# A change to a kernel

A Trainium2 kernel in Tile. Each change is traced through the code before it is run; then its result is given, and at the end why.

## The inputs

From the reference program:

~~~python
D_MODEL = 1024
BATCH = 1
SEQ = 256
DEPTH = 2
DEC_BATCH = 8
DEC_SEQ = 1
PAST_LEN = 256
PAGE_SIZE = 128
HEAD_DIM = 64
MIX_WIDTH = D_MODEL
A_HEADS = (MIX_WIDTH // 2) // HEAD_DIM
A_WIDTH = A_HEADS * HEAD_DIM
B_WIDTH = MIX_WIDTH - A_WIDTH
B_GROUPS = 4
B_GROUP_DIM = B_WIDTH // B_GROUPS
CHUNK = 128
MOBA_BLOCK = 256
MOBA_TOPK = 3
ROPE_THETA = 500000.0
ROPE_DIMS = HEAD_DIM // 4
C_HEADS = (MIX_WIDTH // 2) // HEAD_DIM
C_WIDTH = C_HEADS * HEAD_DIM
D_WIDTH = MIX_WIDTH - C_WIDTH
POOL_WINDOWS = (2, 4, 8, 16)
POOL_GROUPS = len(POOL_WINDOWS)
POOL_GROUP_DIM = D_WIDTH // POOL_GROUPS
POOL_STATE = max(POOL_WINDOWS) - 1
Q_BLOCK = 128
D_FF = ((8 * D_MODEL // 3 + 255) // 256) * 256
CONV_W = 3
EPS = 1e-6
kernel_name = "moba_gmlp_stickbreaking_pool_convffn_step"
~~~

The reference program's inputs, by name, type and shape:

~~~text
x_prompt: float32 [1, 256, 1024]
x_sample: float32 [8, 1, 1024]
cache_l0_kv: float32 [20, 128, 2, 8, 64]
cache_l1_kv: float32 [20, 128, 2, 8, 64]
page_table: int32 [8, 2]
state_l1_pool: float32 [8, 15, 512]
state_ffn_conv: float32 [2, 8, 2, 2816]
l0_norm: float32 [1024]
l0_w_in: float32 [1024, 2560]
l0_sgu_gain: float32 [512]
l0_sgu_w: float32 [4, 128, 128]
l0_sgu_b: float32 [4, 128]
l0_w_out: float32 [1024, 1024]
l1_norm: float32 [1024]
l1_w_in: float32 [1024, 2048]
l1_pool_w: float32 [4, 128, 128]
l1_pool_scale: float32 [512]
l1_w_out: float32 [1024, 1024]
ffn_norm: float32 [2, 1024]
ffn_w_gate: float32 [2, 1024, 2816]
ffn_w_up: float32 [2, 1024, 2816]
ffn_conv_w: float32 [2, 3, 2816]
ffn_conv_b: float32 [2, 2816]
ffn_w_down: float32 [2, 2816, 1024]
final_norm: float32 [1024]
~~~

## The kernel

This version passes the check below.

~~~python
from contextlib import ExitStack
import numpy as np
import concourse.bass as bass
import concourse.tile as tile
from concourse import mybir
from concourse._compat import with_exitstack
F32 = mybir.dt.float32
F32R = mybir.dt.float32r
BF16 = mybir.dt.bfloat16
I32 = mybir.dt.int32
AF = mybir.ActivationFunctionType
ALU = mybir.AluOpType
AX = mybir.AxisListType
PSUM = bass.MemoryType.PSUM
P = 128
D = 1024
KD = D // P
SEQ = 256
NS = 8
T = SEQ + NS
HD = 64
NH = 8
PAST = 256
PAGE = 128
NPG = PAST // PAGE
NPHYS = 20
DFF = 2816
NF = DFF // P
EPS = 1e-6
MMB = 4
JN = 5
KQ = 5
PINM = 8
SQL = 2
XD = (1, 2, 4, 8)
WARM = 8
YD = ((0, 1), (1, 3), (3, 5), (5, 7), (7, 8))
SC0 = 9
SGL = 6
GG = 16
GM = 12
GV = 13.5
GN = 16.1
SQK = 5
STR = 7
SSO = 9.5
STP = 12
GT = 17
GA = 17.5
VP = 17
SAV = 18
AVS = 18.5
MSK = 4.5
KL = 0
VL = 9
SQ = 4
SMO = -0.5
VL1 = 4
SQ1 = 4.5
ZQ0 = 5
ZQ1 = 1
ZC = 1
PM = 13
ZSS = 4.75
ZSC = 6
ZSA = 13
ZSO = 14.75
NA = 4
NB_ = 0.5
NEG = -1e30
SCALE = HD ** -0.5
POOLW = (2, 4, 8, 16)
NST = 15
def _split_order(ms, ks, group):
    half = len(ks) // 2
    out = []
    head, rest = ms[:group], ms[group:]
    for part in (ks[:half], ks[half:]):
        for m in head:
            out += [(m, k) for k in part]
    for m in rest:
        out += [(m, k) for k in ks]
    return out
def _phases():
    k8 = list(range(KD))
    in0 = [(n, t) for n in ("q", "k", "bv", "bu", "v") for t in range(4)]
    q0 = [(m, k) for k in range(KQ) for m in in0[:4]] + [(m, k) for m in in0[:4] for k in range(KQ, KD)]
    in1 = [(n, t) for n in ("q", "k") for t in range(4)]
    in1 += [("u", t) for t in (3, 2, 1, 0)] + [("v", t) for t in range(4)]
    m8 = [("o", t) for t in range(8)]
    kb = [4, 5, 6, 7, 0, 1, 2, 3]
    ff = [(n, j) for j in range(NF) for n in ("g", "u")]
    kf = list(range(NF))
    ph = []
    for l, ins in enumerate((in0, in1)):
        ph.append((f"in{l}", _split_order(ins, k8, 4) if l else q0 + [(m, k) for m in in0[4:] for k in k8]))
        ph.append((f"out{l}", _split_order(m8, kb, 4)))
        ph.append((f"ff{l}", _split_order(ff, k8, 4)))
        ph.append((f"dn{l}", [(m, k) for m in m8 for k in kf]))
    return ph
_PHASES = _phases()
_NB = sum(len(o) for _, o in _PHASES)
C8 = 6
_CHUNKS = [8] * C8 + [16] * ((_NB - 8 * C8) // 16)
assert sum(_CHUNKS) == _NB
_COLS = {"in0": {"q": 0, "k": 4, "v": 8, "bu": 12, "bv": 16}, "in1": {"q": 0, "k": 4, "v": 8, "u": 12}}
def _pack_weights(w_in0, w_out0, w_in1, w_out1, gate, up, down):
    def blocks(w):
        kt, mt = w.shape[0] // P, w.shape[1] // P
        return w.reshape(kt, P, mt, P).transpose(2, 0, 1, 3).reshape(mt * kt, P, P), kt
    mats = {"in0": w_in0, "out0": w_out0, "in1": w_in1, "out1": w_out1}
    for l in range(2):
        mats[f"g{l}"], mats[f"u{l}"], mats[f"dn{l}"] = gate[l], up[l], down[l]
    base, kts, parts, n = {}, {}, [], 0
    for name, w in mats.items():
        b, kts[name] = blocks(w)
        base[name] = n
        parts.append(b)
        n += b.shape[0]
    allb = np.concatenate(parts)
    idx = []
    for ph, order in _PHASES:
        for (n_, t), k in order:
            if ph in _COLS:
                name, m = ph, _COLS[ph][n_] + t
            elif ph.startswith("ff"):
                name, m = n_ + ph[2], t
            else:
                name, m = ph, t
            idx.append(base[name] + m * kts[name] + k)
    out, o = [], 0
    for c in _CHUNKS:
        out.append(allb[np.array(idx[o:o + c])].transpose(1, 0, 2).reshape(-1))
        o += c
    return np.concatenate(out)
_VEC = {}
def _vec_layout():
    o = 0
    for n, w in (("n1", 8), ("f0", 8), ("f1", 8), ("fin", 8), ("sg", 4), ("ps", 4),
                 ("cw", 2 * 3 * NF), ("cb", 2 * NF), ("w00", 4), ("b00", 4)):
        _VEC[n] = (o, w)
        o += w
    return o
_NVEC = _vec_layout()
_CST = {}
def _consts():
    f = np.float32
    parts = []
    def add(name, a):
        full = np.zeros((P, a.shape[1]), f)
        full[: a.shape[0]] = a
        _CST[name] = (sum(x.shape[1] for x in parts), a.shape[1])
        parts.append(full)
    half = 8
    inv = (f(500000.0) ** (-(np.arange(half, dtype=f) * f(2.0) / f(16)))).astype(f)
    pos = np.concatenate([np.arange(SEQ), np.full(NS, PAST)]).astype(f)
    ang = (pos[None, :] * inv[:, None]).astype(f)
    c, s = np.cos(ang.astype(np.float64)).astype(f), np.sin(ang.astype(np.float64)).astype(f)
    C, S = np.ones((P, T), f), np.zeros((P, T), f)
    for b in (0, 64):
        C[b:b + 8], C[b + 8:b + 16] = c, c
        S[b:b + 8], S[b + 8:b + 16] = -s, s
    r = np.arange(P)
    global _ROPE
    _ROPE = np.ascontiguousarray(np.concatenate([C, S], 1))
    add("ident", np.eye(P, dtype=f))
    add("negU", -(r[:, None] >= r[None, :]).astype(f))
    add("m0", np.where(r[None, :] > r[:, None], f(NEG), f(0)).astype(f))
    add("m1", np.where(r[:, None] >= r[None, :], f(NEG), f(0)).astype(f))
    g32, h32 = r // 32, r % 32
    used = (h32 < 2 * NS)[:, None]
    ts = np.arange(4 * NS)[None, :]
    add("sm", (used & (g32[:, None] == ts // NS) & (h32[:, None] // 2 == ts % NS)).astype(f))
    add("hs", (used & (h32[:, None] % 2 == r[None, :] // HD)).astype(f))
    add("icnt", np.concatenate([np.tile((f(1) / np.minimum(np.arange(16) + 1, w).astype(f))[None, :], (P, 1)) for w in POOLW], 1))
    return np.ascontiguousarray(np.concatenate(parts, 1))
_CST_ARR = _consts()
_INS = [
    ("w", (_NB * P * P,)), ("x", (P, KD + KD * T)), ("vec", (P, _NVEC)), ("cst", _CST_ARR.shape), ("rope", (P, 2 * T)),
    ("kt0", (NPHYS, P, 512)), ("vp0", (NPHYS, P, 512)), ("kt1", (NPHYS, P, 512)), ("vp1", (NPHYS, P, 512)),
    ("cstate", (P, 2 * NF * 2 * NS)), ("pstate", (P, 4 * NS * NST)),
    ("sguw", (P, 512)), ("sgub", (P, 512)), ("poolw", (P, 512)),
]
_OUTS = [
    ("y", (KD, P, T)), ("k0", (P, 4, T)), ("v0", (P, 4, T)), ("bvn", (P, 4, NS)),
    ("k1", (P, 4, T)), ("v1", (P, 4, T)), ("poolp", (P, 4, NST)), ("pools", (P, 4, NS, NST)),
    ("cv0", (P, NF, 10)), ("cv1", (P, NF, 10)), ("cs0", (P, NF, NS)), ("cs1", (P, NF, NS)),
]
@with_exitstack
def tile_decoder_step(ctx: ExitStack, tc: tile.TileContext, a):
    nc = tc.nc
    v, s, g, pe = nc.vector, nc.scalar, nc.gpsimd, nc.tensor
    con = ctx.enter_context(tc.tile_pool(name="con", bufs=1))
    rawp = ctx.enter_context(tc.tile_pool(name="rawp", bufs=3))
    wsp = ctx.enter_context(tc.tile_pool(name="wsp", bufs=4))
    up = ctx.enter_context(tc.tile_pool(name="up", bufs=24))
    pp = ctx.enter_context(tc.tile_pool(name="pp", bufs=4))
    sm = ctx.enter_context(tc.tile_pool(name="sm", bufs=3))
    psm = ctx.enter_context(tc.tile_pool(name="psm", bufs=8, space=PSUM))
    def f4(name, shape=(P, 4, T), dt=F32):
        return up.tile(list(shape), dt, tag="u", name=name)
    def mv(name):
        return [f4(f"{name}_{x}", dt=F32R) for x in "hl"]
    def hl(tiles, k):
        return tiles[k // 4][0][:, k % 4, :], tiles[k // 4][1][:, k % 4, :]
    def at(name):
        return psm.tile([P, 512], F32, tag="at", name=name)
    XG = con.tile([P, KD + KD * T], F32, name="XG")
    GAIN = XG[:, :KD]
    X = XG[:, KD:].rearrange("p (m t) -> p m t", t=T)
    VEC = con.tile([P, _NVEC], F32, name="VEC")
    CST = con.tile([P, _CST_ARR.shape[1]], F32, name="CST")
    PT = con.tile([1, NS * NPG], I32, name="PT")
    CSTATE = con.tile([P, 2, NF, 2, NS], F32, name="CSTATE")
    C0 = con.tile([P, 2, NF, NS], F32, name="C0")
    PALL = con.tile([P, 4, NS, 16], F32, name="PALL")
    def vec(n):
        o, w = _VEC[n]
        return VEC[:, o:o + w]
    def cst(n):
        o, w = _CST[n]
        return CST[:, o:o + w]
    chunk_of, off = {}, 0
    coff = []
    for ci, c in enumerate(_CHUNKS):
        coff.append(off)
        for t in range(off // 8, (off + c) // 8):
            chunk_of[t] = ci
        off += c
    NT = _NB // 8
    raws, splits = {}, {}
    def raw(ci):
        if ci not in raws:
            n = _CHUNKS[ci] * P
            r = rawp.tile([P, n], F32, tag="raw", name=f"raw{ci}")
            o = coff[ci] * P * P
            src = a["w"][o:o + P * n].rearrange("(p f) -> p f", p=P)
            raws[ci] = r
            if ci == 0:
                return lambda c, e: nc.sync.dma_start(r[:, c * P:e * P], src[:, c * P:e * P])
            nc.sync.dma_start(r, src)
        return raws[ci]
    LOOK = 3
    pos = [0]
    def split(t):
        for tt in range(len(splits), min(t + (LOOK if pos[0] else 0), NT - 1) + 1):
            ci = chunk_of[tt]
            for c in range(ci, min(ci + 3, len(_CHUNKS))):
                raw(c)
            o = (tt * 8 - coff[ci]) * P
            src = raws[ci][:, o:o + 8 * P]
            h = wsp.tile([P, 8 * P], F32R, tag="wh", name=f"wh{tt}")
            l = wsp.tile([P, 8 * P], F32R, tag="wl", name=f"wl{tt}")
            splits[tt] = (h, l)
            if tt == 0:
                def piece(c, e, h=h, l=l, src=src):
                    c, e = c * P, e * P
                    tc.keep_in_program_order(v.tensor_copy(h[:, c:e], src[:, c:e]))
                    tc.keep_in_program_order(v.tensor_tensor(l[:, c:e], src[:, c:e], h[:, c:e].bitcast(F32), ALU.subtract))
                return piece
            s.activation(h, src, AF.Copy)
            v.tensor_tensor(l, src, h.bitcast(F32), ALU.subtract)
        return splits[t]
    def run(order, rhs, evac, hooks=None):
        hooks = sorted((hooks or {}).items())
        n = 0
        seen, left, ps = {}, {}, {}
        for m, k in order:
            left[m] = left.get(m, 0) + 1
        for m, k in order:
            i = pos[0]
            pos[0] += 1
            h, l = split(i // 8)
            c = (i % 8) * P
            if m not in ps:
                ps[m] = psm.tile([P, 512], F32, tag="at", name=f"mm{i}")
                first = True
            else:
                first = False
            left[m] -= 1
            o = ps[m][:, :T]
            xh, xl = rhs(m, k)
            pe.matmul(o, h[:, c:c + P], xh, start=first, stop=False)
            pe.matmul(o, h[:, c:c + P], xl, start=False, stop=False)
            pe.matmul(o, l[:, c:c + P], xh, start=False, stop=left[m] == 0)
            if left[m] == 0:
                evac(m, o)
            n += 1
            while hooks and n >= 8 * (hooks[0][0] + 1):
                for f in hooks.pop(0)[1]:
                    f()
    orders = dict(_PHASES)
    CS = f4("ropecs", (P, 2, T))
    xcut = [0] + [KD + e * T for e in XD]
    for b, e in zip(xcut, xcut[1:]):
        nc.scalar.dma_start(XG[:, b:e], a["x"][:, b:e])
    part = raw(0)
    part(0, 2)
    part(2, 4)
    part(4, 8)
    raw(1)
    raw(2)
    s.preload_act_table_set("natural_log_exp_and_others")
    warm = con.tile([P, 512], BF16, name="warm")
    v.memset(warm, 1.0)
    pw = at("warm")
    for i in range(WARM):
        tc.keep_in_program_order(pe.matmul(pw, warm[:, :P], warm, start=i == 0, stop=i == WARM - 1))
    def late(dst, src):
        tc.keep_in_program_order(nc.sync.dma_start(dst, src))
    ident = cst("ident")
    ones = con.tile([P, P], F32, name="ones")
    v.memset(ones, 1.0)
    nones = con.tile([P, P], F32, name="nones")
    v.memset(nones, -1.0)
    epst = con.tile([P, 1], F32, name="epst")
    v.memset(epst, EPS)
    def operand_tile(dst, m, src, gain, pin=False):
        h, l = dst[0][:, m % 4, :], dst[1][:, m % 4, :]
        i = s.activation(h, src, AF.Copy, scale=gain)
        j = v.scalar_tensor_tensor(l, src, gain, h.bitcast(F32), ALU.mult, ALU.subtract)
        if pin:
            tc.keep_in_program_order(i)
            tc.keep_in_program_order(j)
    class Norm:
        def __init__(self, name, two=False):
            self.name, self.two, self.last = name, two, []
            self.acc = None
        def add(self, m, pin=False):
            q = sm.tile([P, T], F32, tag="sq", name=f"sq_{self.name}{m}")
            i = s.activation(q, X[:, m, :], AF.Square)
            if pin:
                tc.keep_in_program_order(i)
            if m == KD - 1 and self.two:
                self.last.append(q)
            elif self.acc is None:
                self.acc = q
            elif m == 1:
                n = sm.tile([P, T], F32, tag="acc", name=f"acc_{self.name}", bufs=2)
                g.tensor_tensor(n, self.acc, q, ALU.add)
                self.acc = n
            else:
                g.tensor_tensor(self.acc, self.acc, q, ALU.add)
        def finish(self):
            return rstd_of([self.acc] + self.last, 1.0 / D, self.name)
    def rstd_of(parts, scale, name):
        p = at(f"ns_{name}")
        for i, x in enumerate(parts):
            pe.matmul(p[:, :T], ones, x, start=i == 0, stop=i == len(parts) - 1)
        R = sm.tile([P, T], F32, tag="R", name=f"R_{name}", bufs=2)
        s.activation(R, p[:, :T], AF.Ln, bias=epst, scale=scale)
        s.activation(R, R, AF.Exp, scale=-0.5)
        return R
    def halves(h, l, src):
        s.activation(h, src, AF.Copy)
        v.tensor_tensor(l, src, h.bitcast(F32), ALU.subtract)
    regs = []
    def page_list(cache, name):
        tiles, todo = [], []
        def load(i):
            if len(regs) <= i:
                regs.append(nc.sync.value_load(PT[0:1, i:i + 1], min_val=0, max_val=NPHYS - 1))
            if i % NPG == 0:
                tiles.append(f4(f"{name}_{i}", (P, NPG, 512)))
            late(tiles[i // NPG][:, i % NPG, :], cache[bass.ds(regs[i], 1), :, :].rearrange("o p f -> (o p) f"))
        return tiles, [lambda i=i: load(i) for i in range(NS * NPG)]
    def drip_of(todo, n):
        def f():
            for _ in range(min(n, len(todo))):
                todo.pop(0)()
        return f
    def sample_q(q4, name):
        qz = f4(f"qz_{name}", (P, 4, NS, 32))
        g.memset(qz, 0.0)
        flat = qz.rearrange("p t s c -> p t (s c)")
        for c in range(2):
            b = 64 * c
            v.tensor_copy(flat[b:b + 64, :, c::34], q4[b:b + 64, :, SEQ:T])
        return qz
    def sample_score(ps, qz, kt, seqs):
        for sq in seqs:
            for t in range(4):
                pe.matmul(ps[32 * t:32 * t + 32, :PAST].rearrange("p (g k) -> p g k", g=NPG), qz[:, t, sq, :],
                          kt[sq][:, :, t * P:(t + 1) * P], start=sq == 0, stop=sq == NS - 1, skip_group_check=True)
    def to_pz(src, fn):
        for pg in range(NPG):
            s.activation(PZ[:, pg, :, 0:NH].rearrange("p s (t c) -> p t s c", c=2),
                         src[:, pg * P:(pg + 1) * P].rearrange("p (t x) -> p t x", x=32)[:, :, :2 * NS].rearrange("p t (s c) -> p t s c", c=2), fn)
    def sample_av(msk, pz, vtiles, gr, name):
        pv = at(f"pv_{name}{gr}")
        for pg in range(NPG):
            for j in range(4):
                sq = 4 * gr + j
                mm = pe.matmul(pv[32 * j:32 * j + 32, :], pz[:, pg, sq, :], vtiles[sq][:, pg, :],
                               start=pg == 0, stop=pg == NPG - 1)
                if gr or pg or j:
                    tc.keep_in_program_order(mm)
        s.activation(msk[:, gr], pv, AF.Copy)
    def sample_av_of(st, pz, vtiles, gr, name):
        return lambda: sample_av(st["msk"], pz, vtiles, gr, name)
    def sample_out(msk, name):
        out = []
        for gr in range(2):
            po = at(f"po_{name}{gr}")
            for t in range(4):
                pe.transpose(po[:, 126 * t:126 * t + P], msk[:, gr, t * P:(t + 1) * P], ident)
            for c in range(2):
                out.append((64 * c, 4 * gr, po[64 * c:64 * c + 64, c::32].rearrange("p (t s) -> p t s", s=4)))
        return out
    PZ = con.tile([P, NPG, NS, 32], F32, name="PZ")
    g.memset(PZ, 0.0)
    def v_pair(vt, src, t, name):
        p = at(f"vtp_{name}{t}")
        for kb in range(2):
            pe.transpose(p[:, kb * P:(kb + 1) * P], src[:, kb * P:(kb + 1) * P], ident)
        s.activation(vt[:, :, t * P:(t + 1) * P], p[:, :2 * P].rearrange("p (b d) -> p b d", b=2), AF.Copy)
    def av(name, vt, w, cat):
        pavs = [at(f"pav{name}_{t}") for t in range(4)]
        for t, pav in enumerate(pavs):
            for hh in range(2):
                o, h = pav[64 * hh:64 * hh + 64, :SEQ], 2 * t + hh
                m1 = pe.matmul(o, vt[:, 0, h * HD:(h + 1) * HD], w[t][:, hh, :SEQ], start=True, stop=False)
                if h:
                    tc.keep_in_program_order(m1)
                tc.keep_in_program_order(pe.matmul(o[:, P:], vt[:, 1, h * HD:(h + 1) * HD], w[t][:, hh, SEQ:], start=False, stop=True))
        for t, pav in enumerate(pavs):
            halves(cat[0][:, t, :SEQ], cat[1][:, t, :SEQ], pav[:, :SEQ])
    def gelu_set():
        tc.keep_in_program_order(s.preload_act_table_set("gelu_apprx_tanh_and_others"))
    def lnexp():
        tc.keep_in_program_order(s.preload_act_table_set("natural_log_exp_and_others"))
    class Hooks(dict):
        def at(self, n, f, *args):
            self.setdefault(n, []).append(lambda: f(*args))
    def conv_prep(l):
        cw = vec("cw")
        w = lambda i: cw[:, (l * 3 + i) * NF:(l * 3 + i + 1) * NF].unsqueeze(2).to_broadcast([P, NF, NS])
        t = sm.tile([P, NF, NS], F32, tag="cprep", name=f"cprep{l}", bufs=1)
        g.tensor_tensor(C0[:, l], CSTATE[:, l, :, 0, :], w(0), ALU.mult)
        g.tensor_tensor(t, CSTATE[:, l, :, 1, :], w(1), ALU.mult)
        g.tensor_tensor(C0[:, l], C0[:, l], t, ALU.add)
        nc.sync.dma_start(a[f"cs{l}"], CSTATE[:, l, :, 1, :])
    def ffn(l, xg, R, down_evac, hooks=None):
        cw, cb = vec("cw"), vec("cb")
        wc = lambda i, j: cw[:, (l * 3 + i) * NF + j:(l * 3 + i) * NF + j + 1]
        cvo = sm.tile([P, NF, 10], F32, tag="cvo", name=f"cvo{l}", bufs=1)
        act = [mv(f"a{l}_{i}") for i in range((NF + 3) // 4)]
        xn = [mv(f"xn{l}{i}") for i in range(2)]
        gain = vec(f"f{l}")
        half = {}
        def normalise(m):
            z = sm.tile([P, T], F32, tag="rz", name=f"xr{l}{m}", bufs=2)
            g.tensor_tensor(z, X[:, m, :], R, ALU.mult)
            operand_tile(xn[m // 4], m, z, gain[:, m:m + 1])
        def evac(m, o):
            n, j = m
            if n == "g":
                wk = f4(f"wk{l}_{j}", (P, 2, T))
                C = wk[:, 0, :]
                if j < JN:
                    G = wk[:, 1, :]
                    v.tensor_tensor(G, o, R, ALU.mult)
                else:
                    G = o
                s.activation(C, G, AF.Identity, scale=wc(2, j), bias=cb[:, l * NF + j:l * NF + j + 1])
                v.scalar_tensor_tensor(C[:, 1:SEQ], G[:, 0:SEQ - 1], wc(1, j), C[:, 1:SEQ], ALU.mult, ALU.add)
                v.scalar_tensor_tensor(C[:, 2:SEQ], G[:, 0:SEQ - 2], wc(0, j), C[:, 2:SEQ], ALU.mult, ALU.add)
                v.tensor_tensor(C[:, SEQ:T], C[:, SEQ:T], C0[:, l, j, :], ALU.add)
                s.activation(cvo[:, j, :], G[:, SEQ - 2:T], AF.Copy)
                s.activation(C, C, AF.Gelu_apprx_tanh)
                half[j] = wk
            else:
                wk = half.pop(j)
                C, A = wk[:, 0, :], wk[:, 1, :]
                if j < JN:
                    v.tensor_tensor(A, o, R, ALU.mult)
                    g.tensor_tensor(A, A, C, ALU.mult)
                else:
                    v.tensor_tensor(A, o, C, ALU.mult)
                halves(*hl(act, j), A)
        hk = Hooks()
        for m in range(KD):
            hk.at(NA + NB_ * m, normalise, m)
        run(orders[f"ff{l}"], lambda m, k: hl(xg if m[1] < JN else xn, k), evac, hk)
        nc.sync.dma_start(a[f"cv{l}"], cvo)
        lnexp()
        run(orders[f"dn{l}"], lambda m, k: hl(act, k), down_evac, hooks)
    def residual(gain, name, operand=True):
        xg = [mv(f"xg_{name}{i}") for i in range(2)] if operand else None
        nrm = Norm(name, not operand)
        def evac(m, o):
            m = m[1]
            v.tensor_tensor(X[:, m, :], X[:, m, :], o, ALU.add)
            if operand:
                operand_tile(xg[m // 4], m, X[:, m, :], gain[:, m:m + 1])
            nrm.add(m)
            if not operand:
                s.activation(X[:, m, :], X[:, m, :], AF.Copy, scale=gain[:, m:m + 1])
        return xg, nrm, evac
    def pick(xg):
        return lambda m, k: hl(xg, k)
    def sub(ph, names):
        return [(m, k) for m, k in orders[ph] if m[0] in names]
    xg = [mv(f"xg_0{i}") for i in range(2)]
    nrm = Norm("n0", True)
    piece = split(0)
    pieces = [(0, 2), (2, 4), (4, 8)]
    for m in range(KD):
        if pieces:
            piece(*pieces.pop(0))
        operand_tile(xg[m // 4], m, X[:, m, :], GAIN[:, m:m + 1], pin=m < PINM)
        if m >= SQL:
            nrm.add(m - SQL, pin=m < PINM)
    for m in range(KD - SQL, KD):
        nrm.add(m)
    raw(3)
    late(CS, a["rope"].rearrange("p (c t) -> p c t", c=2))
    split(1)
    raw(4)
    late(VEC, a["vec"])
    late(PT, a["pt"])
    late(CST, a["cst"])
    R = nrm.finish()
    rope = f4("rope")
    v.tensor_tensor(rope[:, 0, :], CS[:, 0, :], R, ALU.mult)
    v.scalar_tensor_tensor(rope[:, 2, :], CS[:, 1, :], SCALE, R, ALU.mult, ALU.mult)
    v.tensor_tensor(rope[:, 1, :], CS[:, 1, :], R, ALU.mult)
    maskb0 = con.tile([P, 384], BF16, name="maskb0")
    maskb1 = con.tile([P, 384], BF16, name="maskb1")
    identb = con.tile([P, P], BF16, name="identb")
    def two(x):
        return x.rearrange("p (b k) -> p b k", k=P)[:, 0:3:2, :]
    def masks():
        tc.keep_in_program_order(v.tensor_copy(maskb0[:, 0:P], cst("m0")))
        v.tensor_copy(maskb0[:, SEQ:384], cst("m0"))
        v.tensor_copy(maskb1[:, 0:P], cst("m1"))
        v.tensor_copy(maskb1[:, SEQ:384], cst("m1"))
        v.tensor_copy(identb, ident)
    q4, k4, v4 = f4("q4"), f4("k4"), f4("v4")
    bv4, bu4 = f4("bv4"), f4("bu4")
    shuf = [(i ^ 8) if i < 16 else i for i in range(32)]
    def in0_evac(m, o):
        n, t = m
        if n in "qk":
            d = (q4 if n == "q" else k4)[:, t, :]
            z = sm.tile([P, T], F32, tag="rz", name=f"rz_{n}{t}", bufs=2)
            v.stream_shuffle(z, o, shuf)
            if n == "q":
                v.scalar_tensor_tensor(d, o, SCALE, rope[:, 0, :], ALU.mult, ALU.mult)
            else:
                v.tensor_tensor(d, o, rope[:, 0, :], ALU.mult)
            g.tensor_tensor(z, z, rope[:, 2 if n == "q" else 1, :], ALU.mult)
            v.tensor_tensor(d, d, z, ALU.add)
        else:
            v.tensor_tensor({"v": v4, "bv": bv4, "bu": bu4}[n][:, t, :], o, R, ALU.mult)
    ktiles, kload = page_list(a["kt0"], "K0")
    vtiles, vload = page_list(a["vp0"], "V0")
    st0 = {}
    vt = f4("vt0", (P, 2, 512))
    catA, catB = mv("catA0"), mv("catB0")
    def heads(t):
        return [(q4[b:b + 64, t, :], k4[b:b + 64, t, :]) for b in (0, 64)]
    def s_qk(t):
        pss, hd = [at(f"S0_{2 * t + i}") for i in range(4)], heads(t) + heads(t + 1)
        for ps in pss:
            pe.matmul(two(ps), identb, two(maskb0), start=True, stop=False, skip_group_check=True)
        for x in (0, 2):
            for ps, (qh, kh) in list(zip(pss, hd))[x:x + 2]:
                tc.keep_in_program_order(pe.matmul(ps[:, 0:P], qh[:, 0:P], kh[:, 0:P], start=False, stop=False, skip_group_check=True))
            for ps, (qh, kh) in list(zip(pss, hd))[x:x + 2]:
                tc.keep_in_program_order(pe.matmul(ps[:, P:384], qh[:, P:SEQ], kh[:, 0:SEQ], start=False, stop=True, skip_group_check=True))
        for i, ps in enumerate(pss):
            s_soft(2 * t + i, ps)
    def s_soft(h, ps):
        st = sm.tile([P, 4], F32, tag="st", name=f"st0_{h}")
        v.tensor_reduce(st[:, 0:1], ps[:, 0:P], AX.X, ALU.max, negate=True)
        v.tensor_reduce(st[:, 1:2], ps[:, P:384], AX.X, ALU.max, negate=True)
        pr = pp.tile([P, 384], F32, tag="p", name=f"p0_{h}")
        s.activation(pr[:, 0:P], ps[:, 0:P], AF.Exp, bias=st[:, 0:1], accum_out=st[:, 2:3])
        s.activation(pr[:, P:384], ps[:, P:384], AF.Exp, bias=st[:, 1:2], accum_out=st[:, 3:4])
        v.reciprocal(st[:, 2:4], st[:, 2:4])
        s.activation(pr[:, 0:P], pr[:, 0:P], AF.Copy, scale=st[:, 2:3])
        s.activation(pr[:, P:384], pr[:, P:384], AF.Copy, scale=st[:, 3:4])
        st0["p", h] = pr
    def s_tr(h):
        pr = st0.pop(("p", h))
        if h % 2 == 0:
            st0["pT", h // 2] = f4(f"pT0_{h // 2}", (P, 2, 384))
        pt = at(f"pt0_{h}")
        for i in range(3):
            pe.transpose(pt[:, i * P:(i + 1) * P], pr[:, i * P:(i + 1) * P], ident)
        s.activation(st0["pT", h // 2][:, h % 2, :], pt[:, :384], AF.Copy)
    def s_av():
        av("0", vt, [st0.pop(("pT", t)) for t in range(4)], catA)
    L1 = PAST + 1
    def sm_soft():
        own = sm.tile([P, 4, 32], F32, tag="own", name="own", bufs=1)
        g.memset(own, 0.0)
        for c in range(2):
            b = 64 * c
            v.tensor_tensor(own[b:b + 64, :, c:2 * NS:2], q4[b:b + 64, :, SEQ:T], k4[b:b + 64, :, SEQ:T], ALU.mult)
        pS = st0["sc"]
        for t in range(4):
            pe.matmul(pS[32 * t:32 * t + 32, PAST:L1], own[:, t, :], ones[:, 0:1], start=True, stop=True, skip_group_check=True)
        st = sm.tile([P, 2], F32, tag="sts", name="sts", bufs=1)
        v.tensor_reduce(st[:, 0:1], pS[:, :L1], AX.X, ALU.max, negate=True)
        pr = pp.tile([P, L1], F32, tag="p", name="psamp")
        s.activation(pr, pS[:, :L1], AF.Exp, bias=st[:, 0:1], accum_out=st[:, 1:2])
        v.reciprocal(st[:, 1:2], st[:, 1:2])
        v.tensor_scalar(pr, pr, st[:, 1:2], None, ALU.mult)
        ow = sm.tile([P, 4 * NS], F32, tag="ow", name="ow", bufs=1)
        v.tensor_scalar(ow, cst("sm"), pr[:, PAST:L1], None, ALU.mult)
        st0["ps"], st0["ow"] = pr, ow
    def sm_tr():
        pr = st0["ps"]
        pP = at("pP")
        for pg in range(NPG):
            pe.transpose(pP[:, pg * P:(pg + 1) * P], pr[:, pg * P:(pg + 1) * P], ident)
        to_pz(pP, AF.Copy)
        pO = at("pO")
        pe.matmul(pO[:, :4 * NS], cst("hs"), st0["ow"], start=True, stop=True)
        ob = sm.tile([P, 4, NS], F32, tag="ob", name="ob", bufs=1)
        s.activation(ob, pO[:, :4 * NS].rearrange("p (t s) -> p t s", s=NS), AF.Copy)
        st0["ob"] = ob
        st0["msk"] = f4("msk0", (P, 2, 512))
    def sm_out():
        osam = sm.tile([P, 4, NS], F32, tag="osam", name="osam", bufs=1)
        v.tensor_tensor(osam, st0["ob"], v4[:, :, SEQ:T], ALU.mult)
        for b, q, po in sample_out(st0["msk"], "l0"):
            o = osam[b:b + 64, :, q:q + 4]
            v.tensor_tensor(o, o, po, ALU.add)
        halves(catA[0][:, :, SEQ:T], catA[1][:, :, SEQ:T], osam)
    sguc = f4("sguc", (P, 2, 4, P))
    def sgu_load():
        late(sguc[:, 0], a["sguw"].rearrange("p (g t) -> p g t", t=P))
        late(sguc[:, 1], a["sgub"].rearrange("p (g t) -> p g t", t=P))
        tril = sm.tile([P, P], F32, tag="tril", name="tril", bufs=1)
        v.tensor_scalar(tril, cst("m0"), 0.0, None, ALU.is_lt)
        v.tensor_tensor(tril, tril, ident, ALU.add)
        g.tensor_tensor(sguc[:, 0], sguc[:, 0], tril.unsqueeze(1).to_broadcast([P, 4, P]), ALU.mult)
    def sum4(e, t4, name):
        acc = sm.tile([P, T], F32, tag="acc", name=name, bufs=2)
        e.tensor_tensor(acc, t4[:, 0, :], t4[:, 1, :], ALU.add)
        e.tensor_tensor(acc, acc, t4[:, 2, :], ALU.add)
        e.tensor_tensor(acc, acc, t4[:, 3, :], ALU.add)
        return acc
    SUM1, SUM2 = v, g
    def gm_mean():
        s.activation(bv4, bv4, AF.Gelu_apprx_tanh)
        st0["acc"] = sum4(SUM1, bv4, "bsum")
    def gm_var():
        pmu = at("pmu")
        pe.matmul(pmu[:, :T], ones, st0["acc"], start=True, stop=True)
        mu = sm.tile([P, T], F32, tag="sq", name="mu")
        s.activation(mu, pmu[:, :T], AF.Copy, scale=1.0 / 512)
        v.tensor_tensor(bv4, bv4, mu.unsqueeze(1).to_broadcast([P, 4, T]), ALU.subtract)
        sq4 = f4("sq4")
        s.activation(sq4, bv4, AF.Square)
        st0["acc"] = sum4(SUM2, sq4, "bsq")
    def gm_norm():
        lnexp()
        Rb = rstd_of([st0["acc"]], 1.0 / 512, "sgu")
        for t in range(4):
            v.scalar_tensor_tensor(bv4[:, t, :], bv4[:, t, :], vec("sg")[:, t:t + 1], Rb, ALU.mult, ALU.mult)
        nc.sync.dma_start(a["bvn"], bv4[:, :, SEQ:T])
        st0["vgt"] = f4("vgt", (P, 2, 512))
    def gm_tr(t):
        v_pair(st0["vgt"], bv4[:, t, :], t, "sgu")
    def gm_gate(t):
        pf = at(f"pf{t}")
        for c in range(2):
            pe.matmul(pf[:, c * P:(c + 1) * P], st0["vgt"][:, c, t * P:(t + 1) * P], sguc[:, 0, t, :], start=True, stop=True)
        v.tensor_tensor(bv4[:, t, :SEQ].rearrange("p (c t) -> p c t", c=2), pf[:, :SEQ].rearrange("p (c t) -> p c t", c=2),
                        sguc[:, 1, t, :].unsqueeze(1).to_broadcast([P, 2, P]), ALU.add)
        g.tensor_scalar(bv4[:, t, SEQ:T], bv4[:, t, SEQ:T], vec("w00")[:, t:t + 1], vec("b00")[:, t:t + 1], ALU.mult, ALU.add)
        g.tensor_tensor(bu4[:, t, :], bu4[:, t, :], bv4[:, t, :], ALU.mult)
        halves(catB[0][:, t, :], catB[1][:, t, :], bu4[:, t, :])
    def gm_gelu():
        s.activation(bu4, bu4, AF.Gelu_apprx_tanh)
    hk = Hooks()
    for n in range(8):
        hk.at(KL + n, drip_of(kload, 2))
        hk.at(VL + n, drip_of(vload, 2))
    def sm_q():
        st0["qz"] = sample_q(q4, "l0")
    def sm_score():
        st0["sc"] = at("sc0")
        sample_score(st0["sc"], st0["qz"], ktiles, range(NS))
    hk.at(SQ, sm_q)
    hk.at(SC0, sm_score)
    hk.at(SGL, sgu_load)
    hk.at(MSK, masks)
    hk.at(GG, gm_gelu)
    hk.at(GM, gm_mean)
    hk.at(GV, gm_var)
    hk.at(GN, gm_norm)
    for t in (0, 2):
        hk.at(SQK + t + 1, s_qk, t)
    for h in range(NH):
        hk.at(STR + h // 2, s_tr, h)
    hk.at(SSO, sm_soft)
    hk.at(STP, sm_tr)
    hk.at(17, lambda: nc.sync.dma_start(a["k0"], k4))
    for t in range(4):
        hk.at(GT, gm_tr, t)
        hk.at(GA, gm_gate, t)
    for t in range(3):
        hk.at(VP + t, lambda t=t: v_pair(vt, v4[:, t, :], t, "v0"))
    hk.at(AVS, sample_av_of(st0, PZ, vtiles, 0, "l0"))
    hk.at(AVS, sample_av_of(st0, PZ, vtiles, 1, "l0"))
    run(orders["in0"], pick(xg), in0_evac, hk)
    nc.sync.dma_start(a["v0"], v4)
    hk = Hooks()
    hk.at(-0.5, lambda: v_pair(vt, v4[:, 3, :], 3, "v0"))
    hk.at(SMO, sm_out)
    hk.at(0, s_av)
    late(CSTATE, a["cstate"].rearrange("p (l j i s) -> p l j i s", l=2, j=NF, i=2))
    for l in range(2):
        conv_prep(l)
    xg, nrm, evac = residual(vec("f0"), "f0")
    run(orders["out0"], pick([catA, catB]), evac, hk)
    R = nrm.finish()
    gelu_set()
    xg1, nrm1, evac = residual(vec("n1"), "n1")
    ktiles, kload = page_list(a["kt1"], "K1")
    vtiles, vload = page_list(a["vp1"], "V1")
    hk = Hooks()
    for n in range(8):
        hk.at(n, drip_of(kload, 2))
    ffn(0, xg, R, evac, hk)
    late(PALL[:, :, :, 0:NST], a["pstate"].rearrange("p (g s i) -> p g s i", g=4, s=NS))
    xg, R = xg1, nrm1.finish()
    q4, k4, v4 = f4("q4b"), f4("k4b"), f4("v4b")
    vt = f4("vt1", (P, 2, 512))
    catA, catB = mv("catA1"), mv("catB1")
    pw = f4("pw", (P, 4, P))
    late(pw, a["poolw"].rearrange("p (g d) -> p g d", d=P))
    plp = sm.tile([P, 4, NST], F32, tag="plp", name="plp", bufs=1)
    icnt = cst("icnt").rearrange("p (g i) -> p g i", g=4)
    st1 = {}
    negU = con.tile([P, P], F32R, name="negU")
    v.tensor_copy(negU, cst("negU"))
    nonesr = con.tile([P, P], F32R, name="nonesr")
    v.tensor_copy(nonesr, nones)
    def softplus(e, z):
        s.activation(e, z, AF.Abs)
        s.activation(e, e, AF.Exp, scale=-1.0)
        s.activation(e, e, AF.Ln, bias=1.0)
        v.scalar_tensor_tensor(e, z, 0.0, e, ALU.max, ALU.add)
    def z_qk(t):
        pss = [at(f"Z1_{2 * t + i}") for i in range(4)]
        hd = [(q4[b:b + 64, u, :], k4[b:b + 64, u, :]) for u in (t, t + 1) for b in (0, 64)]
        for ps in pss:
            pe.matmul(two(ps), identb, two(maskb1), start=True, stop=False, skip_group_check=True)
        for x in (0, 2):
            for ps, (qh, kh) in list(zip(pss, hd))[x:x + 2]:
                tc.keep_in_program_order(pe.matmul(ps[:, 0:SEQ], kh[:, 0:P], qh[:, 0:SEQ], start=False, stop=False, skip_group_check=True))
            for ps, (qh, kh) in list(zip(pss, hd))[x:x + 2]:
                tc.keep_in_program_order(pe.matmul(ps[:, SEQ:384], kh[:, P:SEQ], qh[:, P:SEQ], start=False, stop=False, skip_group_check=True))
        for i, ps in enumerate(pss):
            L = pp.tile([P, 384], F32, tag="p", name=f"L1_{2 * t + i}")
            softplus(L, ps[:, :384])
            st1["z", 2 * t + i] = (ps, L)
    def z_cum(h):
        ps, L = st1.pop(("z", h))
        if h % 2 == 0:
            st1["w", h // 2] = f4(f"w1_{h // 2}", (P, 2, 384))
        lh = pp.tile([P, 384], F32R, tag="ph", name=f"Lh_{h}", bufs=2)
        ll = pp.tile([P, 384], F32R, tag="pl", name=f"Ll_{h}", bufs=2)
        halves(lh, ll, L)
        for x in (lh, ll):
            pe.matmul(ps[:, 0:384], negU, x, start=False, stop=False, skip_group_check=True)
            pe.matmul(ps[:, P:SEQ], nonesr, x[:, SEQ:384], start=False, stop=x is ll, skip_group_check=True)
        s.activation(st1["w", h // 2][:, h % 2, :], ps[:, :384], AF.Exp)
    def z_av():
        av("1", vt, [st1.pop(("w", t)) for t in range(4)], catA)
    def zs_score():
        ps = at("sc1")
        sample_score(ps, sample_q(q4, "l1"), ktiles, range(NS))
        z = st1["zs"] = pp.tile([P, PAST], F32, tag="p", name="zs")
        s.activation(z, ps[:, :PAST], AF.Copy)
    def zs_soft():
        z = st1["zs"]
        pc = at("pc")
        for pg in range(NPG):
            pe.matmul(pc[:, pg * P:(pg + 1) * P], z[:, pg * P:(pg + 1) * P], ident, start=pg == 0, stop=False, skip_group_check=True)
        L = pp.tile([P, PAST], F32, tag="p", name="L1s")
        softplus(L, pc[:, :PAST])
        st1["Ls"] = pc, L
    def zs_cum():
        pc, L = st1["Ls"]
        pe.matmul(pc[:, :PAST], cst("negU"), L, start=False, stop=False, skip_group_check=True)
        pe.matmul(pc[:, :P], nones, L[:, P:PAST], start=False, stop=True, skip_group_check=True)
        to_pz(pc, AF.Exp)
        st1["msk"] = f4("msk1", (P, 2, 512))
    def zs_out():
        osam = sm.tile([P, 4, NS], F32, tag="osam", name="osam1", bufs=1)
        for b, q, po in sample_out(st1["msk"], "l1"):
            v.tensor_copy(osam[b:b + 64, :, q:q + 4], po)
        halves(catA[0][:, :, SEQ:T], catA[1][:, :, SEQ:T], osam)
    def pool_sum(t, o):
        W = POOLW[t]
        PW = 16
        wk = f4(f"pool{t}", (P, 816))
        U, A, B = wk[:, 0:272], wk[:, 272:544], wk[:, 544:816]
        for z in (U, A, B):
            g.memset(z[:, 0:PW], 0.0)
        v.tensor_tensor(U[:, PW:], o[:, :SEQ], R[:, :SEQ], ALU.mult)
        v.tensor_tensor(PALL[:, t, :, NST], o[:, SEQ:T], R[:, SEQ:T], ALU.mult)
        g.tensor_copy(plp[:, t, :], U[:, PW + SEQ - NST:])
        src, w, bufs = U, 1, [A, B]
        while w < W:
            d = bufs.pop(0)
            bufs.append(d)
            v.tensor_tensor(d[:, PW:], src[:, PW:], src[:, PW - w:272 - w], ALU.add)
            src = d
            w *= 2
        pl = sm.tile([P, T], F32, tag="rz", name=f"pl{t}", bufs=2)
        v.scalar_tensor_tensor(pl[:, :SEQ], src[:, PW:], 1.0 / W, U[:, PW:], ALU.mult, ALU.subtract)
        hd = sm.tile([P, 16], F32, tag="hd", name=f"hd{t}", bufs=2)
        v.tensor_tensor(hd[:, :W], src[:, PW:PW + W], icnt[:, t, :W], ALU.mult)
        v.tensor_tensor(pl[:, :W], hd[:, :W], U[:, PW:PW + W], ALU.subtract)
        ss = sm.tile([P, NS], F32, tag="ss", name=f"ss{t}", bufs=2)
        v.tensor_reduce(ss, PALL[:, t, :, 16 - W:16], AX.X, ALU.add)
        v.scalar_tensor_tensor(pl[:, SEQ:T], ss, 1.0 / W, PALL[:, t, :, NST], ALU.mult, ALU.subtract)
        st1["pl", t] = pl
    def pool_mix(t):
        pm = at(f"pm{t}")
        pe.matmul(pm[:, :T], pw[:, t, :], st1.pop(("pl", t)), start=True, stop=True)
        hh, ll = catB[0][:, t, :], catB[1][:, t, :]
        gs = vec("ps")[:, t:t + 1]
        s.activation(hh, pm[:, :T], AF.Copy, scale=gs)
        v.scalar_tensor_tensor(ll, pm[:, :T], gs, hh.bitcast(F32), ALU.mult, ALU.subtract)
    def in1_evac(m, o):
        n, t = m
        if n == "q":
            v.scalar_tensor_tensor(q4[:, t, :], o, SCALE, R, ALU.mult, ALU.mult)
        elif n == "u":
            pool_sum(t, o)
        else:
            v.tensor_tensor((k4 if n == "k" else v4)[:, t, :], o, R, ALU.mult)
    hk = Hooks()
    for n in range(8):
        hk.at(VL1 + n, drip_of(vload, 2))
    hk.at(SQ1, zs_score)
    for t in (0, 2):
        hk.at(ZQ0 + 2 * ZQ1 * t + 1, z_qk, t)
        for h in range(2 * t, 2 * t + 4):
            hk.at(ZQ0 + ZQ1 * h + ZC + 1, z_cum, h)
    hk.at(8, lambda: nc.sync.dma_start(a["k1"], k4))
    for t in range(4):
        hk.at(PM - t, pool_mix, t)
    for t in range(3):
        hk.at(13 + t, lambda t=t: v_pair(vt, v4[:, t, :], t, "v1"))
    hk.at(ZSS, zs_soft)
    hk.at(ZSC, zs_cum)
    for gr in range(2):
        hk.at(ZSA + 1, sample_av_of(st1, PZ, vtiles, gr, "l1"))
    hk.at(ZSO, zs_out)
    run(orders["in1"], pick(xg), in1_evac, hk)
    nc.sync.dma_start(a["v1"], v4)
    hk = Hooks()
    hk.at(-0.5, lambda: v_pair(vt, v4[:, 3, :], 3, "v1"))
    hk.at(0, z_av)
    nc.sync.dma_start(a["poolp"], plp)
    nc.sync.dma_start(a["pools"], PALL[:, :, :, 1:16])
    xg, nrm, evac = residual(vec("f1"), "f1")
    run(orders["out1"], pick([catA, catB]), evac, hk)
    R = nrm.finish()
    gelu_set()
    _, nrm, evac = residual(vec("fin"), "fin", operand=False)
    ffn(1, xg, R, evac)
    R = nrm.finish()
    for i, (m, e) in enumerate(YD):
        x = X[:, m:e, :]
        v.tensor_tensor(x, x, R.unsqueeze(1).to_broadcast([P, e - m, T]), ALU.mult)
        (s if i % 2 else nc.sync).dma_start(a["y"][m:e].rearrange("m p t -> p m t"), x)
def _lay(inp):
    f = {n: np.asarray(x) for n, x in inp.items()}
    x = np.concatenate([f["x_prompt"].reshape(SEQ, D), f["x_sample"].reshape(NS, D)])
    col = lambda w: w.reshape(-1, P).T
    kt = lambda c: c[:, :, 0].reshape(NPHYS, P, 4, P).transpose(0, 3, 2, 1).reshape(NPHYS, P, 512)
    vecs = {"n1": col(f["l1_norm"]), "f0": col(f["ffn_norm"][0]), "f1": col(f["ffn_norm"][1]),
            "fin": col(f["final_norm"]), "sg": col(f["l0_sgu_gain"]), "ps": col(f["l1_pool_scale"]),
            "cw": col(f["ffn_conv_w"].reshape(-1)), "cb": col(f["ffn_conv_b"].reshape(-1)),
            "w00": np.tile(f["l0_sgu_w"][:, 0, 0][None, :], (P, 1)), "b00": np.tile(f["l0_sgu_b"][:, 0][None, :], (P, 1))}
    return {
        "w": _pack_weights(f["l0_w_in"], f["l0_w_out"], f["l1_w_in"], f["l1_w_out"], f["ffn_w_gate"], f["ffn_w_up"], f["ffn_w_down"]),
        "x": np.concatenate([col(f["l0_norm"]), x.T.reshape(KD, P, T).transpose(1, 0, 2).reshape(P, KD * T)], 1),
        "vec": np.concatenate([vecs[n] for n in _VEC], 1),
        "cst": _CST_ARR,
        "rope": _ROPE,
        "kt0": kt(f["cache_l0_kv"]), "vp0": f["cache_l0_kv"][:, :, 1].reshape(NPHYS, P, 512),
        "kt1": kt(f["cache_l1_kv"]), "vp1": f["cache_l1_kv"][:, :, 1].reshape(NPHYS, P, 512),
        "pt": f["page_table"].reshape(1, NS * NPG),
        "cstate": f["state_ffn_conv"].reshape(2, NS, 2, NF, P).transpose(4, 0, 3, 2, 1).reshape(P, -1),
        "pstate": f["state_l1_pool"].reshape(NS, NST, 4, P).transpose(3, 2, 0, 1).reshape(P, -1),
        "sguw": f["l0_sgu_w"].transpose(2, 0, 1).reshape(P, 512),
        "sgub": np.tile(f["l0_sgu_b"].reshape(1, 512), (P, 1)),
        "poolw": f["l1_pool_w"].transpose(1, 0, 2).reshape(P, 512),
    }
def kernel(**inputs):
    import concourse.bacc as _bacc
    from concourse.bass_utils import run_bass_kernel_spmd as _run
    nc = _bacc.Bacc("TRN2", target_bir_lowering=False, num_devices=1)
    lay = _lay(inputs)
    arrays, aps = {}, {}
    for n, arr in lay.items():
        arr = np.ascontiguousarray(arr)
        arrays["in_" + n] = arr
        aps[n] = nc.dram_tensor("in_" + n, arr.shape, mybir.dt.from_np(arr.dtype), kind="ExternalInput").ap()
    for n, shape in _OUTS:
        aps[n] = nc.dram_tensor("out_" + n, shape, F32, kind="ExternalOutput").ap()
    with tile.TileContext(nc, schedule_with_timeline_sim=True) as tc:
        tile_decoder_step(tc, aps)
    r = _run(nc, [arrays], core_ids=[0])
    o = {n: np.asarray(r.results[0]["out_" + n]) for n, _ in _OUTS}
    y = o["y"].transpose(2, 0, 1).reshape(T, D)
    def kv(k, w):
        st = np.stack([o[k].transpose(2, 1, 0).reshape(T, NH, HD), o[w].transpose(2, 1, 0).reshape(T, NH, HD)], 1)
        return st[None, :SEQ], st[SEQ:, None]
    kv0p, kv0s = kv("k0", "v0")
    kv1p, kv1s = kv("k1", "v1")
    bvn = o["bvn"].transpose(2, 1, 0).reshape(NS, 1, 512)
    poolp = o["poolp"].transpose(2, 1, 0).reshape(1, NST, 512)
    pools = o["pools"].transpose(2, 3, 1, 0).reshape(NS, NST, 512)
    cvp, cvs = [], []
    for l in range(2):
        cv = o[f"cv{l}"].transpose(2, 1, 0).reshape(10, DFF)
        cs = o[f"cs{l}"].transpose(2, 1, 0).reshape(NS, DFF)
        cvp.append(cv[None, 0:2])
        cvs.append(np.stack([cs, cv[2:10]], 1))
    out = (y[None, :SEQ], y[SEQ:, None], kv0p, kv0s, bvn, kv1p, kv1s, poolp, pools, np.stack(cvp), np.stack(cvs))
    return tuple(np.ascontiguousarray(z) for z in out)
~~~

## The check

Each version is built for the chip and then run in the instruction-level simulator with its race detector on. The run must end, and the outputs must be finite and agree with the reference within bounds. A version can fail by a data race, a semaphore race, a deadlock, NaN or inf, wrong values, a read of memory that it has not written, or a refusal by the build. The simulator fills memory that was never written with NaN and refuses most reads of bytes that still belong to an earlier tile. Tile gives a tile its slot at its first write; tiles of one tag take their slots in the order in which the code first writes them, while other ready work may be reordered; a deadlock over slots is found when the kernel is built.

## Change 1, to the kernel above

~~~diff
--- before.py
+++ after.py
@@ -196,7 +196,8 @@
     up = ctx.enter_context(tc.tile_pool(name="up", bufs=24))
     pp = ctx.enter_context(tc.tile_pool(name="pp", bufs=4))
     sm = ctx.enter_context(tc.tile_pool(name="sm", bufs=3))
-    psm = ctx.enter_context(tc.tile_pool(name="psm", bufs=8, space=PSUM))
+    psm = ctx.enter_context(tc.tile_pool(name="psm", bufs=MMB, space=PSUM))
+    psa = ctx.enter_context(tc.tile_pool(name="psa", bufs=8 - MMB, space=PSUM))
     def f4(name, shape=(P, 4, T), dt=F32):
         return up.tile(list(shape), dt, tag="u", name=name)
     def mv(name):
@@ -204,7 +205,7 @@
     def hl(tiles, k):
         return tiles[k // 4][0][:, k % 4, :], tiles[k // 4][1][:, k % 4, :]
     def at(name):
-        return psm.tile([P, 512], F32, tag="at", name=name)
+        return psa.tile([P, 512], F32, tag="at", name=name)
     XG = con.tile([P, KD + KD * T], F32, name="XG")
     GAIN = XG[:, :KD]
     X = XG[:, KD:].rearrange("p (m t) -> p m t", t=T)
@@ -273,7 +274,7 @@
             h, l = split(i // 8)
             c = (i % 8) * P
             if m not in ps:
-                ps[m] = psm.tile([P, 512], F32, tag="at", name=f"mm{i}")
+                ps[m] = psm.tile([P, 512], F32, tag="mm", name=f"mm{i}")
                 first = True
             else:
                 first = False
@@ -561,14 +562,15 @@
     def heads(t):
         return [(q4[b:b + 64, t, :], k4[b:b + 64, t, :]) for b in (0, 64)]
     def s_qk(t):
-        pss, hd = [at(f"S0_{2 * t + i}") for i in range(4)], heads(t) + heads(t + 1)
-        for ps in pss:
-            pe.matmul(two(ps), identb, two(maskb0), start=True, stop=False, skip_group_check=True)
-        for x in (0, 2):
-            for ps, (qh, kh) in list(zip(pss, hd))[x:x + 2]:
-                tc.keep_in_program_order(pe.matmul(ps[:, 0:P], qh[:, 0:P], kh[:, 0:P], start=False, stop=False, skip_group_check=True))
-            for ps, (qh, kh) in list(zip(pss, hd))[x:x + 2]:
-                tc.keep_in_program_order(pe.matmul(ps[:, P:384], qh[:, P:SEQ], kh[:, 0:SEQ], start=False, stop=True, skip_group_check=True))
+        pss, hd = [at(f"S0_{2 * t + i}") for i in range(2)], heads(t)
+        for i, ps in enumerate(pss):
+            mm = pe.matmul(two(ps), identb, two(maskb0), start=True, stop=False, skip_group_check=True)
+            if i:
+                tc.keep_in_program_order(mm)
+        for ps, (qh, kh) in zip(pss, hd):
+            tc.keep_in_program_order(pe.matmul(ps[:, 0:P], qh[:, 0:P], kh[:, 0:P], start=False, stop=False, skip_group_check=True))
+        for ps, (qh, kh) in zip(pss, hd):
+            tc.keep_in_program_order(pe.matmul(ps[:, P:384], qh[:, P:SEQ], kh[:, 0:SEQ], start=False, stop=True, skip_group_check=True))
         for i, ps in enumerate(pss):
             s_soft(2 * t + i, ps)
     def s_soft(h, ps):
@@ -694,8 +696,8 @@
     hk.at(GM, gm_mean)
     hk.at(GV, gm_var)
     hk.at(GN, gm_norm)
-    for t in (0, 2):
-        hk.at(SQK + t + 1, s_qk, t)
+    for t in range(4):
+        hk.at(SQK + t, s_qk, t)
     for h in range(NH):
         hk.at(STR + h // 2, s_tr, h)
     hk.at(SSO, sm_soft)
@@ -748,15 +750,16 @@
         s.activation(e, e, AF.Ln, bias=1.0)
         v.scalar_tensor_tensor(e, z, 0.0, e, ALU.max, ALU.add)
     def z_qk(t):
-        pss = [at(f"Z1_{2 * t + i}") for i in range(4)]
-        hd = [(q4[b:b + 64, u, :], k4[b:b + 64, u, :]) for u in (t, t + 1) for b in (0, 64)]
-        for ps in pss:
-            pe.matmul(two(ps), identb, two(maskb1), start=True, stop=False, skip_group_check=True)
-        for x in (0, 2):
-            for ps, (qh, kh) in list(zip(pss, hd))[x:x + 2]:
-                tc.keep_in_program_order(pe.matmul(ps[:, 0:SEQ], kh[:, 0:P], qh[:, 0:SEQ], start=False, stop=False, skip_group_check=True))
-            for ps, (qh, kh) in list(zip(pss, hd))[x:x + 2]:
-                tc.keep_in_program_order(pe.matmul(ps[:, SEQ:384], kh[:, P:SEQ], qh[:, P:SEQ], start=False, stop=False, skip_group_check=True))
+        pss = [at(f"Z1_{2 * t + i}") for i in range(2)]
+        hd = [(q4[b:b + 64, t, :], k4[b:b + 64, t, :]) for b in (0, 64)]
+        for i, ps in enumerate(pss):
+            mm = pe.matmul(two(ps), identb, two(maskb1), start=True, stop=False, skip_group_check=True)
+            if i:
+                tc.keep_in_program_order(mm)
+        for ps, (qh, kh) in zip(pss, hd):
+            tc.keep_in_program_order(pe.matmul(ps[:, 0:SEQ], kh[:, 0:P], qh[:, 0:SEQ], start=False, stop=False, skip_group_check=True))
+        for ps, (qh, kh) in zip(pss, hd):
+            tc.keep_in_program_order(pe.matmul(ps[:, SEQ:384], kh[:, P:SEQ], qh[:, P:SEQ], start=False, stop=False, skip_group_check=True))
         for i, ps in enumerate(pss):
             L = pp.tile([P, 384], F32, tag="p", name=f"L1_{2 * t + i}")
             softplus(L, ps[:, :384])
@@ -843,10 +846,10 @@
     for n in range(8):
         hk.at(VL1 + n, drip_of(vload, 2))
     hk.at(SQ1, zs_score)
-    for t in (0, 2):
-        hk.at(ZQ0 + 2 * ZQ1 * t + 1, z_qk, t)
-        for h in range(2 * t, 2 * t + 4):
-            hk.at(ZQ0 + ZQ1 * h + ZC + 1, z_cum, h)
+    for t in range(4):
+        hk.at(ZQ0 + 2 * ZQ1 * t, z_qk, t)
+        for h in (2 * t, 2 * t + 1):
+            hk.at(ZQ0 + ZQ1 * h + ZC, z_cum, h)
     hk.at(8, lambda: nc.sync.dma_start(a["k1"], k4))
     for t in range(4):
         hk.at(PM - t, pool_mix, t)
~~~

### Trace

**Step 1. The hunks in order.**
- Pools: `psm` goes from 8 to `MMB` = 4 banks, and a new `psa` has 8 - 4 = 4.
- `at()` allocates from `psa`, tag "at".
- `run` allocates accumulators from `psm`, tag "mm".
- `s_qk(t)` makes two `S0_` tiles, not four. The second mask matmul is now kept in program order.
- The `s_qk` hooks move to keys 5, 6, 7, 8, from 6 and 8.
- `z_qk(t)` gets the same treatment with `Z1_` tiles.
- The `z_qk` hooks move to 5, 7, 9, 11. `z_cum(h)` moves to 6+h.

**Step 2. Space and names.** Each tile is `[P, 512]` F32 = 2048 bytes, one bank. One tag per pool gives 4 + 4 = 8 banks, the whole PSUM. `MMB = 4` is defined at module level. `psm.tile` remains only in `run`, and every other PSUM tile goes through `at`. This fits.

**Step 3. Can the "mm" tag run dry?** In `in0`, the first 20 blocks open the four q outputs, which makes four tiles. The remaining 12 blocks close them at n = 23, 26, 29 and 32. k0 then needs a bank, freed by the evacuation of q0. That evacuation needs `rope` and `R`, from `ns_n0`, which is now in `psa` and written in code before `run`. So `R` does not wait on an "mm" bank. `out0` opens four with k in 4..7 and closes them with catA blocks. `ff` opens g0, u0, g1, u1, again four; its evacuations need `R`, whose PSUM tile is in `psa`. `dn` runs one output at a time. Never more than four accumulators are open together, so the tag suffices.

**Step 4. Can `av` get four banks?** `pavs` holds four tiles, and their `halves` follow all the matmuls in code. At out0 key -0.5 come `v_pair` (`vtp_v03`, freed by its copy), then `sm_out` with two `po` tiles, freed by `v.tensor_tensor(o, o, po, ALU.add)`. None of those readers depends on a pav tile. All four banks come free, and the four open out0 accumulators sit in the other pool. Layer 1 is the same with `z_av`; its `zs_out` at 14.75 precedes it. Exactly four, no cycle.

**Step 5. Are q and k ready at the earlier `s_qk` keys?** A hook at key x fires when n >= 8(x+1), after `evac`. k0, k1, k2, k3 finish at 40, 48, 56, 64. `s_qk(0)` at key 5 fires at 48 and reads only t = 0 through `heads(t)`. `s_qk(1)` fires at 56, `s_qk(2)` at 64 and `s_qk(3)` at 72. Every tile read has been written in code. The masks are written at 4.5, i.e. at n = 44, ahead of 48. The only operands the code traces before reading are those written ones.

**Step 6. Does the "p" tag deadlock in `in0`?** It has four slots. Keys 5 and 6 take p0_0 to p0_3. At key 7, `s_qk(2)` was inserted before `s_tr(0)` and `s_tr(1)`, so p0_4 is wanted in code before the instructions that free p0_0. Does `s_tr(0)` need anything held by `s_qk(2)`? Its `pt0_0` takes an "at" bank after S0_4 and S0_5 in first-write order. Those two are first written by mask matmuls, which need no p slot. Banks: S0_0 to S0_3 are freed by their Exp reads, which have slots. S0_4 and S0_5 take two, and `pt0_0` and `pt0_1` take the other two. The transposes are not pinned and neither is the copy to pT, so they can go ahead while the Exp of S0_4 waits. Then p0_0 and p0_1 are freed and p0_4 and p0_5 proceed.

At key 8, S0_6 and S0_7 take banks, `pt0_2` and `pt0_3` take the other two, and these free p0_2 and p0_3 for p0_6 and p0_7. The pinned mask of S0_7 waits only on banks freed by earlier work. "st" has three slots; st0_4 and st0_5 can wait for p slots while holding two, and `s_tr` does not use "st". If st0_6 takes the third, st0_7 waits for st0_4, which gets freed. The cycle does not close.

**Step 7. `in0` from key 9 on.** At key 9, `sc0` holds one bank until the Exp in `sm_soft`; pt0_4 to pt0_7 pass through three. `psamp` needs a p slot, and p0_4 is freed by `s_tr(4)` at key 9. pP and pO, pmu, ns_sgu, vtp, pf, and two `pv` tiles are each drained by an activation or vector op that needs no later bank. The K pages are complete at key 7, before `SC0` = 9.

**Step 8. Layer 1 banks.** q3 finishes at 32, k0 at 40. Key 4.5 takes `sc1`, freed by its copy. Key 4.75 takes `pc`, held to key 6. Key 5 takes Z1_0 and Z1_1. At most four are live. Key 6: `z_cum(0)` then `zs_cum`; neither allocates in `psa`, and both free a bank. Key 7: `z_cum(1)` was inserted in trip t = 0, so it precedes `z_qk(1)`; two banks are needed with none still held by code order. Key 9: `z_cum(3)` then `z_qk(2)`. Key 11: `z_cum(5)` then `z_qk(3)`, then pm2, making three. Key 13: `z_cum(7)`, pm0 and `vtp`. Never above four.

**Step 9. Layer 1 "p" slots and operands.** zs, L1s, L1_0 and L1_1 make four. L1_2 at key 7 finds zs and L1s released. `ph` and `pl` are local to each `z_cum`. z_qk(0) reads only t = 0, with k0 ready at 40 against 48; z_qk(1) fires at 64 with k1 from 48. z_cum(h) at 6+h always follows the z_qk of its pair.

**Step 10. "u" slots.** w1_0 now comes at key 6, ahead of msk1's first write at 14+. At key 11 the live tiles are xg 4, q and k 2, pw 1, catB 2, V pages 8, w 3 and one pool tile: 21. After key 14: xg 4, v4, catB 2, V 8, w 4, vt and msk: 21, under 24. V pages go when `sample_av` runs, before catA is first written.

**Step 11. PSUM flags.** Each S0 or Z1 tile has its own bank: the mask matmul has `start=True` over two of three 128-column blocks, and the rest have `start=False`. The Trainium skill's PSUM page says the first clears the bank's bits, so the middle block is overwritten by its first write, and the masked ones are added to. The real matmuls write the same tile as the mask, so the order is tracked. In S0, columns 128..255 get one write from the second matmul. In Z1, [0:256] and [256:384] are disjoint. This equals the old arithmetic.

**Step 12. Weighing.** The riskiest place is p0_4 wanted ahead of `s_tr(0)`. It closes because two of four banks remain for the line `pe.transpose(pt[:, i * P:(i + 1) * P], pr[:, i * P:(i + 1) * P], ident)` and the copy to pT is unpinned. No fault was found; a pass is expected, with a slot deadlock as the residual risk.

Verdict before the run: it passes the check (chance of passing: 92 in 100).

### Result

The version passed the check.

## Why change 1 passed

A near version deadlocked:

~~~text
DeadlockException: Deadlock detected!
Tile pl1_4613 (needed by I-4620, InstTensorScalarPtr from kernel.py::826) is waiting for a slot of tag 'rz' of pool 'sm' (bufs=2); all of that tag's slots are held by pl2_4554, pl3_4492.
Tile pm3_4669 (needed by I-4670, InstMatmult from kernel.py::830) is waiting for a slot of tag 'at' of pool 'psa' (bufs=4); all of that tag's slots are held by Z1_4_4633, Z1_5_4634, Z1_6_4635, Z1_7_4636.
Tile mm872_4899 (needed by I-4900, InstMatmult from kernel.py::284) is waiting for a slot of tag 'mm' of pool 'psm' (bufs=4); all of that tag's slots are held by mm840_4679, mm848_4741, mm856_4786, mm864_4834.
[cut]
~~~

From that version to this one (the hunks that bear on the fault; 2 others are left out):

~~~diff
--- before.py
+++ after.py
@@ -750,13 +751,14 @@
         v.scalar_tensor_tensor(e, z, 0.0, e, ALU.max, ALU.add)
     def z_qk(t):
-        pss = [at(f"Z1_{2 * t + i}") for i in range(4)]
-        hd = [(q4[b:b + 64, u, :], k4[b:b + 64, u, :]) for u in (t, t + 1) for b in (0, 64)]
-        for ps in pss:
-            pe.matmul(two(ps), identb, two(maskb1), start=True, stop=False, skip_group_check=True)
-        for x in (0, 2):
-            for ps, (qh, kh) in list(zip(pss, hd))[x:x + 2]:
-                tc.keep_in_program_order(pe.matmul(ps[:, 0:SEQ], kh[:, 0:P], qh[:, 0:SEQ], start=False, stop=False, skip_group_check=True))
-            for ps, (qh, kh) in list(zip(pss, hd))[x:x + 2]:
-                tc.keep_in_program_order(pe.matmul(ps[:, SEQ:384], kh[:, P:SEQ], qh[:, P:SEQ], start=False, stop=False, skip_group_check=True))
+        pss = [at(f"Z1_{2 * t + i}") for i in range(2)]
+        hd = [(q4[b:b + 64, t, :], k4[b:b + 64, t, :]) for b in (0, 64)]
+        for i, ps in enumerate(pss):
+            mm = pe.matmul(two(ps), identb, two(maskb1), start=True, stop=False, skip_group_check=True)
+            if i:
+                tc.keep_in_program_order(mm)
+        for ps, (qh, kh) in zip(pss, hd):
+            tc.keep_in_program_order(pe.matmul(ps[:, 0:SEQ], kh[:, 0:P], qh[:, 0:SEQ], start=False, stop=False, skip_group_check=True))
+        for ps, (qh, kh) in zip(pss, hd):
+            tc.keep_in_program_order(pe.matmul(ps[:, SEQ:384], kh[:, P:SEQ], qh[:, P:SEQ], start=False, stop=False, skip_group_check=True))
         for i, ps in enumerate(pss):
             L = pp.tile([P, 384], F32, tag="p", name=f"L1_{2 * t + i}")
@@ -845,8 +847,8 @@
         hk.at(VL1 + n, drip_of(vload, 2))
     hk.at(SQ1, zs_score)
-    for t in (0, 2):
-        hk.at(ZQ0 + 2 * ZQ1 * t + 1, z_qk, t)
-        for h in range(2 * t, 2 * t + 4):
-            hk.at(ZQ0 + ZQ1 * h + ZC + 1, z_cum, h)
+    for t in range(4):
+        hk.at(ZQ0 + 2 * ZQ1 * t, z_qk, t)
+        for h in (2 * t, 2 * t + 1):
+            hk.at(ZQ0 + ZQ1 * h + ZC, z_cum, h)
     hk.at(8, lambda: nc.sync.dma_start(a["k1"], k4))
     for t in range(4):
~~~

The tight place is layer 1 around hook key 10. `pl` tiles use tag "rz" with `bufs=2`, so `pl1` waits until `pool_mix(3)` reads `pl3`, and that needs a bank for `pm3`.

In the near version `z_qk(2)` sits at key 5+4+1 = 10, just ahead of `pool_mix(3)`, and takes `Z1_4` to `Z1_7`, all four "at" slots of `psa`. Their first release, `z_cum(4)`, comes at key 11, after the evacuation of u0. The message shows `pl1` waiting on `pl2` and `pl3`, `pm3` on the four Z1 tiles, and `mm872` (v3) behind `mm840` (u0) and three v accumulators. The link closing the cycle is cut. Likely `w1_2`, first written by `z_cum(4)`, stands behind u0's `pool0` in tag "u", and `pool0` stands behind the two `catB1` tiles, which `pool_mix(3)` writes first and only after `pm3`.

Here `pss` has `range(2)`, and `hk.at(ZQ0 + 2 * ZQ1 * t, z_qk, t)` puts `z_qk(2)` at key 9. `z_cum(4)` lands at key 10, inserted before `pool_mix(3)`. `pm3` meets at most `Z1_4` and `Z1_5`, so a bank is free, and `w1_2` precedes `pool0`. `pl3`, then `pl1`, can proceed.

The original kernel had the groups of four too, but eight shared banks. The deciding rule, tiles of one tag first written in code order, is the check's stated rule; the slot holders come from the message.

The trace in hindsight. The forecast was right. Step 8 decided it: its bank count in code order holds, with at most four live. It skips key 10, where `pm3` is written, and no step looks at tag "rz", so neither the wait of `pm3` for a bank nor the chain `pl1`, `pl3`, `pm3` was ever examined. Step 12's "The riskiest place is p0_4 wanted ahead of `s_tr(0)`" is a judgement that the near run does not support: the printed part of its message names `pl1`, `pm3` and the Z1 tiles, in layer 1. Step 10's key 11 sum of 21 assumes "one pool tile"; `pool1` may also be live while `pl1` waits, giving 22, still under 24. The pass settles the open doubt about slot cycles in layer 0 and layer 1 at build time. It says nothing about a chip.

To carry over. When a PSUM pool is split, check each group that takes all its banks against allocations written between that group and its first release, including those needed to free a small SBUF tag such as "rz".
